# A change to a kernel

A Trainium2 kernel in raw Bass. Each change is traced through the code before it is run; then its result is given, and at the end why.

## The inputs

From the reference program:

~~~python
D_MODEL = 1024
BATCH = 1
SEQ = 256
DEPTH = 2
CHUNK = 64
N_MIXERS = 2
LRU_WIDTH = D_MODEL
LRU_BLOCKS = 8
LRU_BLOCK = LRU_WIDTH // LRU_BLOCKS
CONV_WIDTH = 4
LRU_C = 8.0
FOX_HEADS = 16
FOX_HEAD_DIM = D_MODEL // FOX_HEADS
Q_BLOCK = 2 * CHUNK
D_FF = 7 * D_MODEL // 2
N_EXPERTS = 8
TOP_K = 2
RMS_EPS = 1e-6
N_LRU = (DEPTH + 1) // 2
N_FOX = DEPTH // 2
N_DENSE = (DEPTH + 1) // 2
N_MOE = DEPTH // 2
kernel_name = "hybrid_rglru_fox_moe_trunk"
_drawn_inputs = setup_inputs
def setup_inputs(seed: int = 0) -> dict:
    key = jax.random.key(seed)
    ks = jax.random.split(key, 24)
    f32 = jnp.float32
    nrm = lambda k, shape, s: jax.random.normal(k, shape, f32) * s
    D = D_MODEL
    u = jax.random.uniform(ks[8], (N_LRU, LRU_WIDTH), f32, minval=0.9, maxval=0.999)
    a0 = u ** (1.0 / LRU_C)
    log_lambda = jnp.log(a0) - jnp.log1p(-a0)
    return {
        "x": nrm(ks[0], (BATCH, SEQ, D), 1.0),
        "norm_mix": 1.0 + nrm(ks[1], (DEPTH, D), 0.01),
        "norm_ffn": 1.0 + nrm(ks[2], (DEPTH, D), 0.01),
        "lru_w_in": nrm(ks[3], (N_LRU, D, 2 * LRU_WIDTH), D ** -0.5),
        "lru_conv_w": nrm(ks[4], (N_LRU, CONV_WIDTH, LRU_WIDTH), CONV_WIDTH ** -0.5),
        "lru_conv_b": nrm(ks[5], (N_LRU, LRU_WIDTH), 0.01),
        "lru_w_a": nrm(ks[6], (N_LRU, LRU_BLOCKS, LRU_BLOCK, LRU_BLOCK), LRU_BLOCK ** -0.5),
        "lru_b_a": nrm(ks[7], (N_LRU, LRU_WIDTH), 0.01),
        "lru_w_x": nrm(ks[9], (N_LRU, LRU_BLOCKS, LRU_BLOCK, LRU_BLOCK), LRU_BLOCK ** -0.5),
        "lru_b_x": nrm(ks[10], (N_LRU, LRU_WIDTH), 0.01),
        "lru_log_lambda": log_lambda,
        "lru_w_out": nrm(ks[11], (N_LRU, LRU_WIDTH, D), LRU_WIDTH ** -0.5),
        "fox_w_in": nrm(ks[12], (N_FOX, D, 4 * D + FOX_HEADS), D ** -0.5),
        "fox_b_f": jax.random.uniform(ks[13], (N_FOX, FOX_HEADS), f32, minval=1.0, maxval=6.0),
        "fox_q_gain": 1.0 + nrm(ks[14], (N_FOX, FOX_HEAD_DIM), 0.01),
        "fox_k_gain": 1.0 + nrm(ks[15], (N_FOX, FOX_HEAD_DIM), 0.01),
        "fox_w_out": nrm(ks[16], (N_FOX, D, D), D ** -0.5),
        "ffn_w_gate": nrm(ks[17], (N_DENSE, D, D_FF), D ** -0.5),
        "ffn_w_up": nrm(ks[18], (N_DENSE, D, D_FF), D ** -0.5),
        "ffn_w_down": nrm(ks[19], (N_DENSE, D_FF, D), D_FF ** -0.5),
        "moe_router": nrm(ks[20], (N_MOE, D, N_EXPERTS), D ** -0.5),
        "moe_w_gate": nrm(ks[21], (N_MOE, N_EXPERTS, D, D_FF), D ** -0.5),
        "moe_w_up": nrm(ks[22], (N_MOE, N_EXPERTS, D, D_FF), D ** -0.5),
        "moe_w_down": nrm(ks[23], (N_MOE, N_EXPERTS, D_FF, D), D_FF ** -0.5),
    }
def setup_inputs(seed=0):
    import zlib
    import numpy as np
    out = dict(_drawn_inputs(seed))
    spreads = {}
    factors = {'lru_b_a': 8.0, 'lru_b_x': 4.031, 'fox_q_gain': 4.012, 'fox_k_gain': 4.042}
    for name, (base, spread) in spreads.items():
        noise = np.random.default_rng([zlib.crc32(name.encode()), seed]).standard_normal(out[name].shape)
        drawn = base * np.exp(spread * noise) if base else spread * noise
        out[name] = __import__('jax').numpy.asarray(drawn.astype(out[name].dtype))
    for name, factor in factors.items():
        out[name] = (out[name] * factor).astype(out[name].dtype)
    return out
~~~

## The kernel

This version passes the check below. Parts that the changes do not touch are left out, as marked.

~~~python
from contextlib import ExitStack
import concourse.bass as bass
from concourse import mybir
P = 128
D = 1024
KT = D // P
T = 256
TT = T // P
F = 3584
CW = 512
UK = 4
FC = F // CW
H = 16
HD = D // H
E = 8
# ... lines 16 to 23 left out
FFN_UNITS = FC * 6
N_IN = 8
N_FFN = N_IN + 4
N_FOX = N_FFN + FFN_UNITS
# ... lines 28 to 37 left out
def base(c):
    return 0 if c == 0 else 4 + 6 * (c - 1)
def down(c):
    return base(c + 1) + 4 if c < FC - 1 else FFN_UNITS - 2
PAIRS = 4
PAIR_W = [2 * CW, 2 * CW, 2 * CW, CW]
PAIR_U = [w // CW * 2 for w in PAIR_W]
def group_table(jobs):
# ... lines 46 to 54 left out
    for p in range(PAIRS):
        steps = range(PAIR_U[p])
# ... lines 57 to 96 left out
def hybrid_trunk(nc, x, norm_mix, norm_ffn, lru_w_in, lru_conv_w, lru_conv_b, lru_w_a, lru_b_a, lru_w_x, lru_b_x,
                 lru_log_lambda, lru_w_out, fox_w_in, fox_b_f, fox_q_gain, fox_k_gain, fox_w_out, ffn_w_gate,
                 ffn_w_up, ffn_w_down, moe_router, moe_w_gate, moe_w_up, moe_w_down, out):
    with ExitStack() as ctx:
        def sem(name):
            return ctx.enter_context(nc.semaphore(name))
        def sb(name, shape, dt=F32, where=None):
            return (where or ctx).enter_context(nc.sbuf_tensor(name, shape, dt))
        ps = ctx.enter_context(nc.psum_tensor("ps", [P, 8, CW], F32))
# ... lines 106 to 108 left out
        X = sb("X", [P, TT, D])
# ... lines 110 to 117 left out
        hT_hi = sb("hT_hi", [P, KT, T], F32R)
        hT_lo = sb("hT_lo", [P, KT, T], F32R)
        ident = sb("ident", [P, P])
# ... lines 121 to 134 left out
        rstd = sb("rstd", [P, 8])
        mhalf = sb("mhalf", [P, H])
        PAR_CONVW, PAR_CONVB, PAR_BA, PAR_BX, PAR_LAM, PAR_MIX, PAR_FFN = 0, 32, 40, 48, 56, 64, 80
# ... lines 138 to 149 left out
        rw2 = sb("rw2", [P, KT, 2 * E], F32R)
# ... lines 151 to 154 left out
        with ExitStack() as a1:
            xpad = sb("xpad", [P, KT, CONV - 1 + T], where=a1)
            xc = sb("xc", [P, KT, T], where=a1)
            rg = sb("rg", [P, KT, T], where=a1)
            gi = sb("gi", [P, KT, T], where=a1)
            av = sb("av", [P, KT, T], where=a1)
            yb = sb("yb", [P, KT, T], where=a1)
# ... lines 162 to 168 stand in the diff
            qT_hi = sb("qT_hi", [P, KT, T], F32R, where=a3)
            qT_lo = sb("qT_lo", [P, KT, T], F32R, where=a3)
            V_hi = sb("V_hi", [P, TT, D], F32R, where=a3)
            V_lo = sb("V_lo", [P, TT, D], F32R, where=a3)
            pT_hi = sb("pT_hi", [P, 2, 4, P], F32R, where=a3)
            pT_lo = sb("pT_lo", [P, 2, 4, P], F32R, where=a3)
            with ExitStack() as k3:
                kT_hi = sb("kT_hi", [P, KT, T], F32R, where=k3)
                kT_lo = sb("kT_lo", [P, KT, T], F32R, where=k3)
# ... lines 178 to 213 left out
        early = [rows3[:, 0:UK * CW], early_b[:]]
        hTf_hi, hTf_lo = (h[:].rearrange("p k t -> p (k t)") for h in (hT_hi, hT_lo))
        xg_hi, xg_lo = (h[:, 0:D].rearrange("p (k s) -> p k s", s=P) for h in (hTf_hi, hTf_lo))
        y_hi = (hTf_hi[:, D:2 * D], yl_hi[:])
        y_lo = (hTf_lo[:, D:2 * D], yl_lo[:])
# ... lines 219 to 224 stand in the diff
        lo_done = sem("lo_done")
        used = sem("used")
        x_in, par_in, wax_in, small_in, gb_in = (sem(s) for s in ("x_in", "par_in", "wax_in", "small_in", "gb_in"))
        consts, pow_done, gx_done = sem("consts"), sem("pow_done"), sem("gx_done")
        par_T, xn_T, gate_r, gate_i, f_mm, f_cum, f_T, qk_T, scored, probs_T, pv_done, o_T, routed, slotted = (
            sem(s) for s in ("par_T", "xn_T", "gate_r", "gate_i", "f_mm", "f_cum", "f_T", "qk_T", "scored",
                             "probs_T", "pv_done", "o_T", "routed", "slotted"))
        sumsq, h_hi, lam_exp, small_hi, xp_in, gelu, sig_r, sig_i, a_exp, th_done, mult_done, z_hi = (
            sem(s) for s in ("sumsq", "h_hi", "lam_exp", "small_hi", "xp_in", "gelu", "sig_r", "sig_i", "a_exp",
                             "th_done", "mult_done", "z_hi"))
        f_silu, f_ahi, squared, f_exp, fT_hi_done, qk_hi, v_hi, g_sig, exped, pT_hi_done, o_hi, w_exp, hn_hi_done = (
            sem(s) for s in ("f_silu", "f_ahi", "squared", "f_exp", "fT_hi_done", "qk_hi", "v_hi", "g_sig",
                             "exped", "pT_hi_done", "o_hi", "w_exp", "hn_hi_done"))
        chain, par_done, ms_done, xn_done, h_lo, conv_done, lam_neg, lam_done, small_lo, m2_done, z_done, z_lo = (
            sem(s) for s in ("chain", "par_done", "ms_done", "xn_done", "h_lo", "conv_done", "lam_neg", "lam_done",
                             "small_lo", "m2_done", "z_done", "z_lo"))
        x_done, f_act, f_alo, f_neg, f_log, f_negF, fT_lo_done, ssq_done, qn_done, qk_lo, v_lo, nmax = (
            sem(s) for s in ("x_done", "f_act", "f_alo", "f_neg", "f_log", "f_negF", "fT_lo_done", "ssq_done",
                             "qn_done", "qk_lo", "v_lo", "nmax"))
        pT_lo_done, o_done, o_lo, hn_done, hn_lo_done, picked, w_diff, blocks, zeros, edges, qkg_done, const_r = (
            sem(s) for s in ("pT_lo_done", "o_done", "o_lo", "hn_done", "hn_lo_done", "picked", "w_diff", "blocks",
                             "zeros", "edges", "qkg_done", "const_r"))
        m_T, m_TS, m_gat = (sem(s) for s in ("m_T", "m_TS", "m_gat"))
        m_scat = [sem(f"m_scat{j}") for j in range(2)]
        m_yhi, m_silu, m_thi, m_ST, m_xh = (sem(s) for s in ("m_yhi", "m_silu", "m_thi", "m_ST", "m_xh"))
        m_ylo, m_acc, m_act, m_tlo, m_S, m_xl, m_col, m_fin = (
# ... lines 251 to 257 stand in the diff
        def swiglu_units(gate, up, dn):
# ... lines 259 to 265 stand in the diff
        def front_units():
            for col in (2, 3, 0, 1):
                for rows in (0, UK):
                    yield lru_w_in[0], rows, col
            for col in (0, 1):
                for rows in (0, UK):
                    yield lru_w_out[0], rows, col
            yield from swiglu_units(ffn_w_gate[0], ffn_w_up[0], ffn_w_down[0])
# ... lines 274 to 288 left out
        def _(sp):
            for t in range(TT):
                sp.dma_start(X[:, t], x[0, t * P:(t + 1) * P, :]).then_inc(x_in, 16)
            for load in par_loads[4:]:
                sp.dma_start(*load).then_inc(par_in2, 16)
# ... lines 294 to 348 left out
        def _(pool):
# ... lines 350 to 383 left out
            for cc in range(4):
                pool.wait_ge(ssq_done, 2 * cc + 2)
                pool.tensor_tensor(ssq[:, 2], ssq[:, 1], mhalf[:], ALU.pow).then_inc(pow_done, 1)
                pool.wait_ge(pow_done, 3 + 2 * cc + 1)
                pool.tensor_tensor(ssq[:, 2].rearrange("p (t h) -> p t h", t=TT),
                                   ssq[:, 2].rearrange("p (t h) -> p t h", t=TT),
                                   rstd[:, 4:6].unsqueeze(2).to_broadcast([P, TT, 8]), ALU.mult).then_inc(pow_done, 1)
            pool.wait_ge(o_T, 4)
            pool.dma_start(gb[:], norm_ffn[1].partition_broadcast(P)).then_inc(gb_in, 16)
            pool.wait_ge(x_done, 6)
# ... lines 394 to 398 left out
        def _(act):
            nxt = [0]
            def hi_to(n, group=None):
                first = 0 if group is None else group.m0
                last = N_MOE + LR - 1 if group is None else first + group.jobs * FFN_UNITS - 1
                while first + nxt[0] <= min(first + n, last):
                    m = first + nxt[0]
                    n_early = early_at(m, group)
                    if n_early is not None:
                        src = early[n_early]
                        act.wait_ge(early_in[n_early], 16)
                    else:
                        pos = raw_place(m, group)[0]
                        src = raw[:, pos % RR]
                        act.wait_ge(landed[pos % RR], (group or FIRST_H).landed(pos))
                    if m >= HR:
                        act.wait_ge(used, (group or FIRST_H).units(m - HR + 1 - (group or FIRST_H).m0))
# ... lines 416 to 435 stand in the diff
            act.wait_ge(x_in, 32)
            squares(0)
            hi_to(0)
            act.wait_ge(par_done, 1)
# ... lines 440 to 443 left out
            for ch in range(2):
                hi_to(2 * ch + 3)
                act.wait_ge(used, 2 * ch + 2)
                for i in range(2):
                    bank = 4 + 2 * ch + i
                    nc.scalar.activation(xpad[:, 4 * ch + 2 * i:4 * ch + 2 * i + 2, CONV - 1:],
                                         ps[:, bank].rearrange("p (c t) -> p c t", t=T), ACT.Copy).then_inc(xp_in, 1)
# ... lines 451 to 459 left out
            act.wait_ge(sig_r, KT)
            for c in range(KT):
                nc.scalar.activation(av[:, c], rg[:, c], ACT.Exp, scale=lt[:, 4, c:c + 1]).then_inc(a_exp, 1)
                nc.scalar.activation(rg[:, c], rg[:, c], ACT.Tanh, scale=lt[:, 5, c:c + 1]).then_inc(th_done, 1)
# ... lines 464 to 468 left out
            for ch in range(2):
                act.wait_ge(used, 2 * ch + 6)
                nc.scalar.activation(yb[:, 4 * ch:4 * ch + 4].rearrange("p c t -> p (c t)"),
                                     ps[:, 2 * ch:2 * ch + 2].rearrange("p b n -> p (b n)"),
                                     ACT.Gelu_apprx_tanh).then_inc(gelu, 1)
            for g in range(2):
                act.wait_ge(z_done, g + 1)
# ... lines 476 to 502 stand in the diff
                bank = 2 * (cc % 4)
                hi_to(m + 2)
                act.wait_ge(used, m + 1)
                both = ps[:, bank:bank + 2].rearrange("p b n -> p (b n)")
                if cc < 4:
# ... lines 508 to 514 stand in the diff
                        nc.scalar.activation(V_hi[:, t, 0:CW], ps[:, bank + t], ACT.Copy,
                                             scale=rstd[:, 4 + t:5 + t]).then_inc(v_hi, 1)
                if cc == 0:
                    act.wait_ge(f_neg, 1)
                    nc.scalar.activation(fx[:, 2], fx[:, 1], ACT.Exp).then_inc(f_exp, 1)
                if cc == 4:
                    act.wait_ge(f_T, 1)
                    nc.scalar.activation(nFT[0:H, :], ps[0:H, 4, 0:T], ACT.Copy).then_inc(fT_hi_done, 1)
                if 1 <= cc <= 4:
# ... lines 524 to 526 left out
                    nc.scalar.activation(dst.rearrange("p c t -> p (c t)"),
                                         ps[:, 2 * q:2 * q + 2].rearrange("p b n -> p (b n)"), ACT.Copy,
                                         scale=qkg[:, q // 2:q // 2 + 1]).then_inc(qk_hi, 1)
# ... lines 530 to 557 left out
            def outputs_T_hi(*rounds):
                for r in rounds:
                    act.wait_ge(o_T, r + 1)
                    nc.scalar.activation(qT_hi[:, 2 * r:2 * r + 2].rearrange("p k t -> p (k t)"), ps[:, O_BANKS[r]],
                                         ACT.Copy).then_inc(o_hi, 1)
# ... lines 563 to 580 left out
            probs_hi(9, 10)
            outputs_T_hi(0, 1)
            hi_to(N_FOXOUT + 1)
            probs_hi(11)
# ... lines 585 to 593 stand in the diff
                act.wait_ge(hn_done, t + 1)
                nc.scalar.activation(hn_hi[:, t], hn[:, t], ACT.Copy).then_inc(hn_hi_done, 1)
            act.wait_ge(w_diff, 1)
            nc.scalar.activation(tv[:, 3], tv[:, 2], ACT.Exp).then_inc(w_exp, 1)
# ... lines 598 to 601 left out
            def gathered_hi(group):
                act.wait_ge(m_gat, group.nth(1, 2))
                if group.jobs == 1:
                    nc.scalar.activation(xg_hi[:].rearrange("p k s -> p (k s)"), both(4), ACT.Copy).then_inc(m_xh, 1)
                else:
                    nc.scalar.activation(xg_hi[:], pair_view()[:, :, 0:P], ACT.Copy)
                    nc.scalar.activation(xl[:, :, 0:HD], pair_view()[:, :, P:P + HD], ACT.Copy).then_inc(m_xh, 1)
            def gathered_lo(group):
                act.wait_ge(m_gat, group.nth(2, 2))
                if group.jobs == 1:
                    nc.scalar.activation(xg_lo[:].rearrange("p k s -> p (k s)"), both(6), ACT.Copy).then_inc(m_xl, 1)
                else:
                    nc.scalar.activation(xg_lo[:], pair_view()[:, :, 0:P], ACT.Copy)
                    nc.scalar.activation(xl[:, :, HD:P], pair_view()[:, :, P:P + HD], ACT.Copy).then_inc(m_xl, 1)
            def y_to_hi(job, done, weighed):
                act.wait_ge(used, done)
# ... lines 618 to 620 left out
            def silu(group, p):
                act.wait_ge(used, group.units(group.unit("G", 0, p, -1) + 1))
                nc.scalar.activation(gt[:, 0:PAIR_W[p]], both(4, PAIR_W[p]), ACT.Silu).then_inc(m_silu, 1)
# ... lines 624 to 726 left out
        def _(pe):
            mm = nc.tensor.matmul
            def tokens_unit(m, b, src, k0, tiles, dst, first, last, steps=range(UK)):
                pe.wait_ge(lo_done, at(m + 1, FFN_UNITS, b))
                for k in steps:
                    for t in range(tiles):
                        hi, lo = src(k0 + k, t)
                        mm(dst(t), hi, whi[:, m % HR, k * CW:(k + 1) * CW], start=first and k == 0, stop=False)
                        mm(dst(t), hi, wlo[:, m % LR, k * CW:(k + 1) * CW], start=False, stop=False)
                        ins = mm(dst(t), lo, whi[:, m % HR, k * CW:(k + 1) * CW], start=False, stop=last and k == UK - 1)
                    if k == UK - 1:
                        ins.then_inc(used, 1)
            def weights_unit(m, bank, half):
                pe.wait_ge(lo_done, m + 1)
                for c in range(4):
                    dst = ps[:, bank + c // 2, (c % 2) * T:(c % 2 + 1) * T]
                    for k in range(UK):
                        kk = half * UK + k
                        wh, wl = (w[:, m % n, k * CW + c * P:k * CW + (c + 1) * P] for w, n in ((whi, HR), (wlo, LR)))
                        mm(dst, wh, hT_hi[:, kk], start=half == 0 and k == 0 and c % 2 == 0, stop=False,
                           skip_group_check=True)
                        mm(dst, wh, hT_lo[:, kk], start=False, stop=False, skip_group_check=True)
                        ins = mm(dst, wl, hT_hi[:, kk], start=False, stop=half == 1 and k == UK - 1,
                                 skip_group_check=True)
                ins.then_inc(used, 1)
            def transposes(src, done, banks=(0, 1, 2, 3), k0=0):
                for n, bank in enumerate(banks):
                    for k in range(2):
                        for t in range(TT):
                            ins = nc.tensor.transpose(ps[:, bank, k * T + t * P:k * T + (t + 1) * P],
                                                      src(t, k0 + 2 * n + k), ident[:])
# ... lines 758 to 767 stand in the diff
            pe.wait_ge(par_in, 16 * 4)
            pe.wait_ge(par_in2, 16 * 3)
            nc.tensor.transpose(ps[:, 7, 0:96], par_rows[:], ident[0:96, 0:96]).then_inc(par_T, 1)
            pe.wait_ge(xn_done, 2)
            transposes(of_xn, xn_T)
            def lru_gates(ch):
                for g, (bank0, done, read) in enumerate(((4, gate_r, sig_r), (6, gate_i, sig_i))):
                    for i in range(4):
# ... lines 776 to 780 left out
                        mm(ps[:, bank0 + i // 2, (i % 2) * T:(i % 2 + 1) * T], wax[:, g, c], xc[:, c],
                           start=i % 2 == 0, stop=True, skip_group_check=True).then_inc(done, 1)
            for n in range(8):
                if n < 2:
                    pe.wait_ge(h_lo, 4 * n + 4)
                if n == 0:
                    pe.wait_ge(par_done, 1)
                weights_unit(n, (4, 6, 0, 2)[n // 2], n % 2)
# ... lines 789 to 791 left out
                    for ch in range(2):
                        lru_gates(ch)
            for i in range(4):
                if i < 2:
# ... lines 796 to 826 stand in the diff
                for c in range(4):
                    for t in range(TT):
                        ins = nc.tensor.transpose(ps[:, 2 * q + c // 2, (c % 2) * T + t * P:(c % 2) * T + (t + 1) * P],
                                                  src[:, t, c * P:(c + 1) * P], ident[:])
                ins.then_inc(qk_T, 1)
            for cc in range(5):
                if cc == 3:
                    pe.wait_ge(f_negF, 1)
                if cc >= 4:
                    pe.wait_ge(qk_lo, cc - 3)
# ... lines 837 to 844 stand in the diff
                        for k in range(KT):
                            hi, lo = of_hT(k, t)
                            for n, a in enumerate((hi, lo)):
                                ins = mm(ps[:, 7, t * 2 * H:(t + 1) * 2 * H], a, wf2[:, k],
                                         start=t == 0 and k == 0 and n == 0, stop=k == KT - 1 and n == 1,
                                         skip_group_check=True)
                    ins.then_inc(f_mm, 1)
                if cc == 1:
# ... lines 853 to 855 left out
                    mm(ps[:, 7, 64 + H:64 + 2 * H], upper[:], fx[:, 7, 1], start=False, stop=True,
                       skip_group_check=True).then_inc(f_cum, 1)
# ... lines 858 to 864 left out
            def scores(i):
                s, p = i // 2, i % 2
                rows = slice(p * HD, (p + 1) * HD)
                for qt in range(TT):
                    for part in range(1 + qt):
# ... lines 870 to 876 left out
                        mm(ps[:, bank].rearrange("p (j k) -> p j k", k=w), ident_r[:],
                           mask_r[:, T - w:T].unsqueeze(1).to_broadcast([P, CW // w, w]), start=False, stop=False,
                           skip_group_check=True)
                        for n, j in enumerate(js):
# ... lines 881 to 883 left out
                            mm(dst, qT_hi[rows, c, qs], kT_hi[rows, c, 0:w], start=False, stop=False,
                               skip_group_check=True)
                            mm(dst, qT_hi[rows, c, qs], kT_lo[rows, c, 0:w], start=False, stop=False,
                               skip_group_check=True)
                            ins = mm(dst, qT_lo[rows, c, qs], kT_hi[rows, c, 0:w], start=False, stop=True,
                                     skip_group_check=True)
# ... lines 890 to 898 left out
            def values(*rounds):
                for r in rounds:
# ... lines 901 to 903 left out
                    for a in range(4):
# ... lines 905 to 909 left out
                        mm(dst, pT_hi[:, r % 2, a], V_hi[:, kt, vs], start=r % 3 == 0 and a == 0, stop=False,
                           skip_group_check=True)
                        mm(dst, pT_hi[:, r % 2, a], V_lo[:, kt, vs], start=False, stop=False, skip_group_check=True)
                        ins = mm(dst, pT_lo[:, r % 2, a], V_hi[:, kt, vs], start=False, stop=kt == qt,
                                 skip_group_check=True)
# ... lines 915 to 920 left out
            def out_unit(n, *steps):
                pe.wait_ge(o_lo, 2 * (n // 2) + 2)
                tokens_unit(N_FOXOUT + n, None,
                            lambda k, t: (qT_hi[:, k, t * P:(t + 1) * P], qT_lo[:, k, t * P:(t + 1) * P]),
                            UK * (n // 2), TT, lambda t: ps[:, X_BANKS[n % 2] + t], n // 2 == 0, n // 2 == 1,
                            steps or range(UK))
# ... lines 927 to 976 left out
            values(11)
            out_unit(0)
            out_unit(1, 0, 1)
            pe.wait_ge(o_done, 32)
# ... lines 981 to 997 stand in the diff
                       stop=True)
            keep_busy(12)
            pe.wait_ge(picked, 1)
            sel = tk[:, 9]
            mm(ps[:, 7, 32:32 + E], upper[:], sel[:, 0], start=True, stop=True, skip_group_check=True)
            mm(ps[:, 7, 40:40 + E], ones[:], sel[:, 0], start=False, stop=False, skip_group_check=True)
            mm(ps[:, 7, 40:40 + E], upper[:], sel[:, 1], start=False, stop=True, skip_group_check=True)
            mm(ps[:, 7, 64:64 + E], ones[:], sel[:, 0], start=False, stop=False, skip_group_check=True)
            mm(ps[:, 7, 64:64 + E], ones[:], sel[:, 1], start=False, stop=True,
               skip_group_check=True).then_inc(slotted, 1)
# ... lines 1008 to 1048 left out
            def light_sum(group, kind, p):
                copied, summed = (l_gcopy, l_gsum) if kind == "G" else (l_ucopy, l_usum)
                pe.wait_ge(copied, group.light(p + 1, PAIRS))
                for h in range(PAIR_W[p] // CW):
                    ins = mm(ps[:, 6 + h], shift[HD:P], gl_lo[:, h * CW:(h + 1) * CW], start=False, stop=True,
                             skip_group_check=True)
                ins.then_inc(summed, 1)
            def heavy_unit(group, i, src, bank, first, last):
# ... lines 1057 to 1059 left out
                for k in range(tiles):
                    hi, lo = src(k)
# ... lines 1062 to 1218 left out
        def _(dve):
# ... lines 1220 to 1225 left out
            def lo_to(n, group=None):
                first = 0 if group is None else group.m0
                last = N_MOE + LR - 1 if group is None else first + group.jobs * FFN_UNITS - 1
                while first + nxt[0] <= min(first + n, last):
                    m = first + nxt[0]
                    dve.wait_ge(hi_done, m + 1 if group is None else group.units(nxt[0] + 1))
                    n_early = early_at(m, group)
                    src = raw[:, raw_place(m, group)[0] % RR] if n_early is None else early[n_early]
                    if m >= LR:
                        dve.wait_ge(used, m - LR + 1 if group is None else group.units(nxt[0] - LR + 1))
                    nc.vector.tensor_tensor(wlo[:, m % LR], src, whi[:, m % HR].bitcast(F32),
                                            ALU.subtract).then_inc(lo_done, 1)
                    nxt[0] += 1
            def mean_squares(r):
                nc.vector.tensor_tensor_reduce(xn[:, 1], X[:, 1], X[:, 1], 1.0, 0.0, ALU.mult, ALU.add,
                                               ss[:, 2 * r + 1:2 * r + 2]).then_inc(sumsq_v, 1)
                dve.wait_ge(sumsq, r + 1)
                dve.wait_ge(sumsq_v, r + 1)
# ... lines 1244 to 1250 stand in the diff
                else:
                    nc.vector.scalar_tensor_tensor(out=m, in0=ssh[:, r % 2, 1], scalar=1.0 / D, in1=m, op0=ALU.mult,
                                                   op1=ALU.add).then_inc(ms_done, 1)
            def normalise(r, count):
                dve.wait_ge(pow_done, count)
# ... lines 1256 to 1265 stand in the diff
            def log1p(y, tmp):
                den, s, s2 = tmp
                link(nc.vector.tensor_scalar(den, y, 2.0, None, ALU.add))
                link(nc.vector.reciprocal(den, den))
# ... lines 1270 to 1277 left out
            def add_to_x(bank, j):
                xj = X[:, :, j * CW:(j + 1) * CW]
                nc.vector.tensor_tensor(xj, ps[:, bank:bank + 2], xj, ALU.add).then_inc(x_done, 1)
# ... lines 1281 to 1301 left out
            for ch in range(2):
                lo_to(2 * ch + 3)
                cs = range(4 * ch, 4 * ch + 4)
                for w in range(CONV):
                    for c in cs:
                        src = xpad[:, c, w:w + T]
                        scale = par[:, PAR_CONVW + 8 * w + c:PAR_CONVW + 8 * w + c + 1]
# ... lines 1309 to 1349 left out
            nc.vector.tensor_copy(ident_r[:], ident[:]).then_inc(const_r, 1)
            nc.vector.tensor_tensor(head_row[:], ident[:, 0:H], ident[:, 32:32 + H], ALU.add).then_inc(const_r, 1)
            nc.vector.tensor_copy(mask_r[:], mask[:]).then_inc(const_r, 1)
            nc.vector.tensor_copy(shift[HD:P, 0:HD], ident[HD:P, HD:P]).then_inc(const_r, 1)
            nc.vector.tensor_copy(shift[HD:P, HD:P], ident[HD:P, 0:HD]).then_inc(const_r, 1)
# ... lines 1355 to 1358 left out
            for j in range(2):
                lo_to(N_IN + 2 * j + 3)
                dve.wait_ge(used, N_IN + 2 * j + 2)
                add_to_x(2 * j, j)
                if j == 0:
                    dve.wait_ge(small_hi, 2)
                    nc.vector.tensor_tensor(wf2[:, :, H:], wf[:], wf2[:, :, 0:H].bitcast(F32), ALU.subtract
# ... lines 1366 to 1389 stand in the diff
                for t in range(TT):
                    ins = nc.vector.scalar_tensor_tensor(out=V_lo[:, t, cols], in0=ps[:, bank + t],
                                                         scalar=rstd[:, 4 + t:5 + t],
# ... lines 1393 to 1399 stand in the diff
            link(nc.vector.tensor_tensor(rms2, rstd[:, 4:6], rstd[:, 4:6], ALU.mult))
            link(nc.vector.tensor_scalar(rms2, rms2, 1.0 / HD, None, ALU.mult))
            for cc in range(5):
                m = N_FOX + 2 * cc + 1
                bank = 2 * (cc % 4)
                lo_to(m + 2)
                if cc < 4:
                    dve.wait_ge(squared, cc + 1)
                    nc.vector.tensor_reduce(ssq[:, 0], junk[:].rearrange("p (h d) -> p h d", d=HD), AX_X, ALU.add
                                            ).then_inc(ssq_done, 1)
                    dve.wait_ge(ssq_done, 2 * cc + 1)
# ... lines 1411 to 1417 left out
                if cc < 4:
                    dve.wait_ge(pow_done, 3 + 2 * cc + 2)
# ... lines 1420 to 1448 left out
                if 1 <= cc <= 4:
                    q = cc - 1
                    hi, lo = (a[:, 4 * (q % 2):4 * (q % 2) + 4].rearrange("p c t -> p (c t)")
# ... lines 1452 to 1486 left out
            def outputs_T_lo(*rounds):
                for r in rounds:
                    dve.wait_ge(o_hi, r + 1)
                    nc.vector.tensor_tensor(qT_lo[:, 2 * r:2 * r + 2].rearrange("p k t -> p (k t)"), ps[:, O_BANKS[r]],
                                            qT_hi[:, 2 * r:2 * r + 2].rearrange("p k t -> p (k t)").bitcast(F32),
                                            ALU.subtract).then_inc(o_lo, 1)
# ... lines 1493 to 1511 left out
            lo_to(N_FOXOUT + 1)
            probs_lo(11)
            outputs(2)
            outputs(3)
            lo_to(N_FOXOUT + 3)
            outputs_T_lo(2, 3)
            for j in range(2):
# ... lines 1519 to 1530 stand in the diff
            dve.wait_ge(routed, 1)
            dve.wait_ge(pow_done, 12)
            halves = ps[:, 7, 0:TT * 2 * E].rearrange("p (t h e) -> p t h e", t=TT, h=2)
            for t in range(TT):
                ins = nc.vector.tensor_scalar(tk[:, 10, t], halves[:, t, 0], rstd[:, 6 + t:7 + t], None, ALU.mult)
            link(ins)
            for t in range(TT):
                ins = nc.vector.scalar_tensor_tensor(out=tk[:, 0, t], in0=halves[:, t, 1], scalar=rstd[:, 6 + t:7 + t],
# ... lines 1539 to 1553 left out
            nc.vector.tensor_tensor(tv[:, 2], tv[:, 1], tv[:, 0], ALU.subtract).then_inc(w_diff, 1)
# ... lines 1555 to 1750 left out
~~~

## The check

Each version is built for the chip and then run in the instruction-level simulator with its race detector on. The run must end, and the outputs must be finite and agree with the reference within bounds. A version can fail by a data race, a semaphore race, a deadlock, NaN or inf, wrong values, a read of memory that it has not written, or a refusal by the build. The simulator fills memory that was never written with NaN and refuses most reads of bytes that still belong to an earlier tile.

## Change 1, to the kernel above

~~~diff
--- before.py
+++ after.py
@@ -162,7 +162,7 @@
             wax = yb[:].rearrange("p k t -> p (k t)").rearrange("p (g c j) -> p g c j", g=2, c=KT)
             lt = sb("lt", [P, 6, 8], where=a1)
         with ExitStack() as a2:
-            sil = sb("sil", [P, 4, T], where=a2)
+            sil = sb("sil", [P, TT, CW], where=a2)
             fT_hi = sb("fT_hi", [P, 2, 4, T], F32R, where=a2)
             fT_lo = sb("fT_lo", [P, 2, 4, T], F32R, where=a2)
         with ExitStack() as a3:
@@ -219,6 +219,8 @@
         gl_lo = gl_r[HD:P]
         O_BANKS = (1, 2, 6, 7)
         X_BANKS = (1, 4)
+        T_BANK0 = (0, 4, 0, 0)
+        LEFT, RIGHT = range(UK), range(UK, KT)
         T_BANK = {"H": (2, 2), "HL": (0, 4)}
         landed = [sem(f"landed{i}") for i in range(RR)]
         hi_done = sem("hi_done")
@@ -251,7 +253,7 @@
             sem(s) for s in ("m_ylo", "m_acc", "m_act", "m_tlo", "m_S", "m_xl", "m_col", "m_fin"))
         l_gcopy, l_gsum, l_silu, l_ucopy, l_usum, l_act, l_T, l_thi, l_tlo = (
             sem(s) for s in ("l_gcopy", "l_gsum", "l_silu", "l_ucopy", "l_usum", "l_act", "l_T", "l_thi", "l_tlo"))
-        out_done, sumsq_v, par_in2 = sem("out_done"), sem("sumsq_v"), sem("par_in2")
+        out_done, sumsq_v, par_in2, ff_T = sem("out_done"), sem("sumsq_v"), sem("par_in2"), sem("ff_T")
         early_in = [sem(f"early_in{i}") for i in range(len(EARLY))]
         def unit_of(w, rows, col):
             return w[rows * P:(rows + UK) * P, col * CW:(col + 1) * CW].rearrange("(k p) n -> p k n", p=P)
@@ -259,7 +261,10 @@
             def d(c):
                 return [(dn, c * UK, j) for j in range(2)]
             for c in range(FC):
-                yield from [(gate, 0, c), (gate, UK, c), (up, 0, c), (up, UK, c)]
+                if c:
+                    yield from [(gate, 0, c), (gate, UK, c), (up, 0, c), (up, UK, c)]
+                else:
+                    yield from [(gate, 0, c), (up, 0, c), (gate, UK, c), (up, UK, c)]
                 if c:
                     yield from d(c - 1)
             yield from d(FC - 1)
@@ -416,20 +421,18 @@
                     nc.scalar.activation(whi[:, m % HR], src, ACT.Copy).then_inc(hi_done, 1)
                     nxt[0] += 1
             def squares(r):
-                if r:
-                    act.wait_ge(sumsq, r)
                 nc.scalar.activation(junk[:], X[:, 0, :], ACT.Square, accum_out=ss[:, 2 * r:2 * r + 1]
                                      ).then_inc(sumsq, 1)
             def stream_squares(r, half):
                 for t in range(TT):
                     act.wait_ge(x_done, 2 * r - 1 + half)
-                    act.wait_ge(sumsq, 4 * r - 6 + 2 * half + t)
+                    act.wait_ge(sumsq, 4 * r - 3 + 2 * half + t)
                     nc.scalar.activation(junk[:, 0:CW], X[:, t, half * CW:(half + 1) * CW], ACT.Square,
                                          accum_out=ssh[:, r % 2, half, t:t + 1]).then_inc(sumsq, 1)
-            def transposed_hi(r):
-                for k in range(KT):
+            def transposed_hi(r, ks=range(KT)):
+                for k in ks:
                     act.wait_ge(xn_T, 4 * r + k // 2 + 1)
-                    nc.scalar.activation(hT_hi[:, k], ps[:, k // 2, (k % 2) * T:(k % 2 + 1) * T], ACT.Copy,
+                    nc.scalar.activation(hT_hi[:, k], ps[:, T_BANK0[r] + k // 2, (k % 2) * T:(k % 2 + 1) * T], ACT.Copy,
                                          scale=par[:, GAIN[r] + k:GAIN[r] + k + 1]).then_inc(h_hi, 1)
             for load in par_loads[0:4]:
                 act.dma_start(*load).then_inc(par_in, 16)
@@ -476,27 +479,34 @@
                 nc.scalar.activation(hT_hi[:, 4 * g:4 * g + 4], yb[:, 4 * g:4 * g + 4], ACT.Copy).then_inc(z_hi, 1)
                 if g == 0:
                     hi_to(9)
-            hi_to(N_FFN)
+            hi_to(N_FFN - 1)
             act.wait_ge(small_in, 16 * 7)
             nc.scalar.activation(wf2[:, :, 0:H], wf[:], ACT.Copy).then_inc(small_hi, 1)
             nc.scalar.activation(rw2[:, :, 0:E], rw[:], ACT.Copy).then_inc(small_hi, 1)
+            hi_to(N_FFN)
+            stream_squares(1, 0)
             hi_to(N_FFN + 1)
-            act.wait_ge(x_done, 2)
-            squares(1)
-            transposed_hi(1)
+            transposed_hi(1, LEFT)
+            hi_to(N_FFN + 2)
+            stream_squares(1, 1)
+            transposed_hi(1, RIGHT)
+            act.wait_ge(pow_done, 2)
             for c in range(FC):
-                hi_to(N_FFN + base(c) + 3)
-                act.wait_ge(used, N_FFN + base(c) + 2)
+                hi_to(N_FFN + base(c) + (4 if c else 5))
+                act.wait_ge(used, N_FFN + base(c) + (2 if c else 3))
                 if c:
-                    act.wait_ge(f_alo, c)
-                nc.scalar.activation(sil[:].rearrange("p c t -> p (c t)"),
-                                     ps[:, 0:2].rearrange("p b n -> p (b n)"), ACT.Silu).then_inc(f_silu, 1)
-                hi_to(N_FFN + base(c) + 6)
-                act.wait_ge(f_act, c + 1)
-                nc.scalar.activation(fT_hi[:, c % 2], sil[:], ACT.Copy).then_inc(f_ahi, 1)
+                    act.wait_ge(ff_T, c)
+                for t in range(TT):
+                    nc.scalar.activation(sil[:, t], ps[:, t], ACT.Silu, scale=rstd[:, 2 + t:3 + t]).then_inc(f_silu, 1)
+                hi_to(N_FFN + base(c) + 7)
+                act.wait_ge(ff_T, c + 1)
+                nc.scalar.activation(fT_hi[:, c % 2].rearrange("p c t -> p (c t)"),
+                                     ps[:, 2:4].rearrange("p b n -> p (b n)"), ACT.Copy).then_inc(f_ahi, 1)
             hi_to(N_FOX + 1)
+            transposed_hi(2, LEFT)
             stream_squares(2, 0)
-            transposed_hi(2)
+            hi_to(N_FOX + 2)
+            transposed_hi(2, RIGHT)
             stream_squares(2, 1)
             for cc in range(5):
                 m = N_FOX + 2 * cc + 1
@@ -508,7 +518,7 @@
                     if cc:
                         act.wait_ge(ssq_done, 2 * cc)
                     else:
-                        act.wait_ge(sumsq, 6)
+                        act.wait_ge(sumsq, 9)
                     nc.scalar.activation(junk[:], both, ACT.Square).then_inc(squared, 1)
                 else:
                     for t in range(TT):
@@ -585,9 +595,10 @@
             gate_sigmoid(1)
             hi_to(N_FOXOUT + 3)
             outputs_T_hi(2, 3)
+            transposed_hi(3, LEFT)
             hi_to(N_MOE + 1)
             stream_squares(3, 0)
-            transposed_hi(3)
+            transposed_hi(3, RIGHT)
             stream_squares(3, 1)
             hi_to(N_MOE + 2)
             for t in range(TT):
@@ -758,10 +769,10 @@
                     ins.then_inc(done, 1)
             def of_xn(t, k):
                 return xn[:, t, k * P:(k + 1) * P]
-            def stream_transposes(count):
-                for half in range(2):
-                    pe.wait_ge(x_done, count + half)
-                    transposes(lambda t, k: X[:, t, k * P:(k + 1) * P], xn_T, (2 * half, 2 * half + 1), UK * half)
+            def stream_transposes(r, half):
+                pe.wait_ge(x_done, 2 * r - 1 + half)
+                bank = T_BANK0[r] + 2 * half
+                transposes(lambda t, k: X[:, t, k * P:(k + 1) * P], xn_T, (bank, bank + 1), UK * half)
             def of_hT(k, t):
                 return hT_hi[:, k, t * P:(t + 1) * P], hT_lo[:, k, t * P:(t + 1) * P]
             pe.wait_ge(consts, 9)
@@ -796,31 +807,47 @@
                     pe.wait_ge(z_lo, i + 1)
                 tokens_unit(N_IN + i, None, of_hT, UK * (i % 2), TT, lambda t: ps[:, 2 * (i // 2) + t],
                             i % 2 == 0, i % 2 == 1)
-            pe.wait_ge(xn_done, 4)
-            transposes(of_xn, xn_T)
-            def ffn_down(c):
-                pe.wait_ge(f_alo, c + 1)
-                for j in range(2):
-                    tokens_unit(N_FFN + down(c) + j, None,
-                                lambda k, t: (fT_hi[:, c % 2, k, t * P:(t + 1) * P],
-                                              fT_lo[:, c % 2, k, t * P:(t + 1) * P]),
-                                0, TT, lambda t: ps[:, 4 + 2 * j + t], c == 0, c == FC - 1)
-            for c in range(FC):
+                if i == 2:
+                    stream_transposes(1, 0)
+            def ffn_half(n, bank, half):
+                tokens_unit(n, None, of_hT, UK * half, TT, lambda t: ps[:, bank + t], half == 0, half == 1)
+            def ffn_transposes(c):
+                pe.wait_ge(f_act, 2 * c + 2)
+                for k in range(UK):
+                    for t in range(TT):
+                        ins = nc.tensor.transpose(ps[:, 2 + k // 2, (k % 2) * T + t * P:(k % 2) * T + (t + 1) * P],
+                                                  sil[:, t, k * P:(k + 1) * P], ident[:])
+                ins.then_inc(ff_T, 1)
+            def ffn_down(c, j, steps=range(UK)):
+                tokens_unit(N_FFN + down(c) + j, None,
+                            lambda k, t: (fT_hi[:, c % 2, k, t * P:(t + 1) * P],
+                                          fT_lo[:, c % 2, k, t * P:(t + 1) * P]),
+                            0, TT, lambda t: ps[:, 4 + 2 * j + t], c == 0, c == FC - 1, steps)
+            pe.wait_ge(h_lo, 12)
+            ffn_half(N_FFN, 0, 0)
+            stream_transposes(1, 1)
+            ffn_half(N_FFN + 1, 2, 0)
+            pe.wait_ge(h_lo, 16)
+            ffn_half(N_FFN + 2, 0, 1)
+            ffn_half(N_FFN + 3, 2, 1)
+            for c in range(1, FC):
                 n = N_FFN + base(c)
+                pe.wait_ge(f_silu, 2 * c)
+                ffn_half(n, 0, 0)
+                if c == 1:
+                    ffn_transposes(0)
+                ffn_half(n + 1, 0, 1)
+                pe.wait_ge(f_alo, c)
                 for half in range(2):
-                    if c == 0:
-                        pe.wait_ge(h_lo, 8 + 4 * half + 4)
-                    elif half == 0:
-                        pe.wait_ge(f_silu, c)
-                    weights_unit(n + half, 0, half)
-                if c:
-                    pe.wait_ge(f_act, c)
-                for half in range(2):
-                    weights_unit(n + 2 + half, 2, half)
-                if c:
-                    ffn_down(c - 1)
-            ffn_down(FC - 1)
-            stream_transposes(3)
+                    ffn_half(n + 2 + half, 2, half)
+                ffn_down(c - 1, 0)
+                ffn_transposes(c)
+                ffn_down(c - 1, 1)
+            pe.wait_ge(f_alo, FC)
+            ffn_down(FC - 1, 0)
+            ffn_down(FC - 1, 1, (0, 1))
+            stream_transposes(2, 0)
+            ffn_down(FC - 1, 1, (2, 3))
             def qk_transposes(q):
                 pe.wait_ge(qn_done, q + 1)
                 src = xn[:, q % 2].rearrange("p (t n) -> p t n", t=TT)
@@ -837,8 +864,11 @@
                 for half in range(2):
                     if cc == 0:
                         pe.wait_ge(h_lo, 16 + 4 * half + 4)
-                    tokens_unit(N_FOX + 2 * cc + half, None, of_hT, UK * half, TT,
-                                lambda t: ps[:, 2 * (cc % 4) + t], half == 0, half == 1)
+                    for steps in ((0, 1), (2, 3)):
+                        tokens_unit(N_FOX + 2 * cc + half, None, of_hT, UK * half, TT,
+                                    lambda t: ps[:, 2 * (cc % 4) + t], half == 0, half == 1, steps)
+                        if cc == 0 and half == 0 and steps[0] == 0:
+                            stream_transposes(2, 1)
                 if cc == 0:
                     pe.wait_ge(small_lo, 2)
                     for t in range(TT):
@@ -981,17 +1011,22 @@
             transposes(gated, o_T, O_BANKS[2:4], UK)
             out_unit(1, 2, 3)
             out_unit(2)
-            out_unit(3)
-            stream_transposes(5)
-            for k in range(KT):
-                pe.wait_ge(h_lo, 24 + k + 1)
-                for t in range(TT):
-                    hi, lo = of_hT(k, t)
-                    for n, a in enumerate((hi, lo)):
-                        ins = mm(ps[:, 7, t * 2 * E:(t + 1) * 2 * E], a, rw2[:, k],
-                                 start=t == 0 and k == 0 and n == 0, stop=k == KT - 1 and n == 1,
-                                 skip_group_check=True)
-            ins.then_inc(routed, 1)
+            def router(ks):
+                for k in ks:
+                    pe.wait_ge(h_lo, 24 + k + 1)
+                    for t in range(TT):
+                        hi, lo = of_hT(k, t)
+                        for n, a in enumerate((hi, lo)):
+                            ins = mm(ps[:, 7, t * 2 * E:(t + 1) * 2 * E], a, rw2[:, k],
+                                     start=t == 0 and k == 0 and n == 0, stop=k == KT - 1 and n == 1,
+                                     skip_group_check=True)
+                return ins
+            out_unit(3, 0, 1)
+            stream_transposes(3, 0)
+            out_unit(3, 2, 3)
+            router(LEFT)
+            stream_transposes(3, 1)
+            router(RIGHT).then_inc(routed, 1)
             def keep_busy(count):
                 for n in range(count):
                     mm(ps[:, 4 + n % 2], ident_r[:], hT_hi[:, 0:2].rearrange("p k t -> p (k t)"), start=True,
@@ -1244,7 +1279,7 @@
                 nc.vector.tensor_scalar(ms[:, 2 * r:2 * r + 2], ss[:, 2 * r:2 * r + 2], 1.0 / D, EPS, ALU.mult, ALU.add
                                         ).then_inc(ms_done, 1)
             def stream_mean_squares(r, half):
-                dve.wait_ge(sumsq, 4 * r - 4 + 2 * half)
+                dve.wait_ge(sumsq, 4 * r - 1 + 2 * half)
                 m = ms[:, 2 * r:2 * r + 2]
                 if half == 0:
                     link(nc.vector.tensor_scalar(m, ssh[:, r % 2, 0], 1.0 / D, EPS, ALU.mult, ALU.add))
@@ -1256,10 +1291,11 @@
                 for t in range(TT):
                     nc.vector.tensor_scalar(xn[:, t], X[:, t], rstd[:, 2 * r + t:2 * r + t + 1], None, ALU.mult
                                             ).then_inc(xn_done, 1)
-            def transposed_lo(r):
-                for k in range(KT):
+            def transposed_lo(r, ks=range(KT)):
+                for k in ks:
                     dve.wait_ge(h_hi, 8 * r + 2 * (k // 2) + 2)
-                    nc.vector.scalar_tensor_tensor(out=hT_lo[:, k], in0=ps[:, k // 2, (k % 2) * T:(k % 2 + 1) * T],
+                    nc.vector.scalar_tensor_tensor(out=hT_lo[:, k],
+                                                   in0=ps[:, T_BANK0[r] + k // 2, (k % 2) * T:(k % 2 + 1) * T],
                                                    scalar=par[:, GAIN[r] + k:GAIN[r] + k + 1],
                                                    in1=hT_hi[:, k].bitcast(F32), op0=ALU.mult, op1=ALU.subtract
                                                    ).then_inc(h_lo, 1)
@@ -1366,24 +1402,33 @@
                                             ).then_inc(small_lo, 1)
                     nc.vector.tensor_tensor(rw2[:, :, E:], rw[:], rw2[:, :, 0:E].bitcast(F32), ALU.subtract
                                             ).then_inc(small_lo, 1)
-            dve.wait_ge(x_done, 2)
-            mean_squares(1)
-            normalise(1, 2)
-            transposed_lo(1)
+                    stream_mean_squares(1, 0)
+                    lo_to(N_FFN)
+                    transposed_lo(1, LEFT)
+            stream_mean_squares(1, 1)
+            lo_to(N_FFN + 2)
+            transposed_lo(1, RIGHT)
+            dve.wait_ge(pow_done, 2)
             for c in range(FC):
                 lo_to(N_FFN + base(c) + 5)
                 dve.wait_ge(used, N_FFN + base(c) + 4)
-                dve.wait_ge(f_silu, c + 1)
-                nc.vector.tensor_tensor(sil[:].rearrange("p c t -> p (c t)"), sil[:].rearrange("p c t -> p (c t)"),
-                                        ps[:, 2:4].rearrange("p b n -> p (b n)"), ALU.mult).then_inc(f_act, 1)
+                dve.wait_ge(f_silu, 2 * c + 2)
+                for t in range(TT):
+                    nc.vector.scalar_tensor_tensor(out=sil[:, t], in0=ps[:, 2 + t], scalar=rstd[:, 2 + t:3 + t],
+                                                   in1=sil[:, t], op0=ALU.mult, op1=ALU.mult).then_inc(f_act, 1)
                 lo_to(N_FFN + base(c) + 6)
                 dve.wait_ge(f_ahi, c + 1)
-                nc.vector.tensor_tensor(fT_lo[:, c % 2], sil[:], fT_hi[:, c % 2].bitcast(F32), ALU.subtract
+                nc.vector.tensor_tensor(fT_lo[:, c % 2].rearrange("p c t -> p (c t)"),
+                                        ps[:, 2:4].rearrange("p b n -> p (b n)"),
+                                        fT_hi[:, c % 2].rearrange("p c t -> p (c t)").bitcast(F32), ALU.subtract
                                         ).then_inc(f_alo, 1)
-            for j in range(2):
-                lo_to(N_FOX + j)
-                dve.wait_ge(used, N_FOX - 1 + j)
-                add_to_x(4 + 2 * j, j)
+            lo_to(N_FOX)
+            dve.wait_ge(used, N_FOX - 1)
+            add_to_x(4, 0)
+            transposed_lo(2, LEFT)
+            lo_to(N_FOX + 1)
+            dve.wait_ge(used, N_FOX)
+            add_to_x(6, 1)
             def values_to_lo(half, bank):
                 dve.wait_ge(v_hi, 2 * half + 2)
                 cols = slice(half * CW, (half + 1) * CW)
@@ -1393,7 +1438,7 @@
                                                          in1=V_hi[:, t, cols].bitcast(F32), op0=ALU.mult,
                                                          op1=ALU.subtract)
                 ins.then_inc(v_lo, 1)
-            transposed_lo(2)
+            transposed_lo(2, RIGHT)
             stream_mean_squares(2, 0)
             stream_mean_squares(2, 1)
             dve.wait_ge(pow_done, 3)
@@ -1519,12 +1564,14 @@
                 lo_to(N_MOE + j)
                 dve.wait_ge(used, N_FOXOUT + j + 3)
                 add_to_x(X_BANKS[j], j)
+                if j == 0:
+                    transposed_lo(3, LEFT)
+                    stream_mean_squares(3, 0)
             rank = tk[:, 1]
             for t in range(TT):
                 ins = nc.vector.tensor_scalar(rank[:, t], iota[:, 0:E], -1.0, float(E + 1), ALU.mult, ALU.add)
             link(ins)
-            stream_mean_squares(3, 0)
-            transposed_lo(3)
+            transposed_lo(3, RIGHT)
             stream_mean_squares(3, 1)
             def bc(a):
                 return a.unsqueeze(2).to_broadcast([P, TT, E])
~~~

### Trace

1. Hunks in order.
- `sil` becomes [P, TT, CW], the same 4 KiB per partition.
- `T_BANK0 = (0, 4, 0, 0)`, `LEFT`, `RIGHT` and semaphore `ff_T` are added.
- `swiglu_units` yields c=0 as gate0, up0, gate4, up4.
- ACT: `squares` loses a wait, `stream_squares` and `transposed_hi` get new counts and banks, and the FFN loop is rewritten. `transposed_hi(3, LEFT)` now stands before `hi_to(N_MOE + 1)`.
- PE: `stream_transposes(r, half)`, a token-major FFN with `ffn_transposes`, split steps at cc=0, a split router, and `out_unit(3)` split in two.
- DVE: `stream_mean_squares` count, `transposed_lo` by halves, the FFN loop, and `add_to_x` interleaved with the halves for r=1, 2, 3.

2. `sumsq` counts. `squares(0)` gives 1. `stream_squares(1, ·)` waits 1, 2, 3, 4 and ends at 5; r=2 waits 5 to 8 and ends at 9; r=3 waits 9 to 12. `stream_mean_squares` waits `4 * r - 1 + 2 * half`: 3 and 5, then 7 and 9, then 11 and 13. The cc=0 wait of 9 agrees. `ssh[:, r % 2]` uses slots 1, 0, 1; r=3 reuses the slot of r=1 long after its read. These counts close.

3. Does the r=1 LEFT half overwrite `hT` while the LRU output units read it? Units i=0..3 read k halves 0, 4, 0, 4. `stream_transposes(1, 0)` comes after i=2, so only k 4..7 is still read, and LEFT writes k 0..3. PE matmuls complete in program order, as the Trainium skill's TensorE page states, so `xn_T` 5 and 6 imply unit i=2 is finished. RIGHT transposes come after i=3. Banks 4..7 last held the LRU gates, whose readers precede z. Closed.

4. Do the r=1 waits close a cycle? With N_FFN=12, PE after unit 10 waits `x_done` 1. DVE reaches it after `lo_to(11)`, needing `hi_done` 12, which ACT supplies with `hi_to(N_FFN - 1)` before any wait on `x_done`. Then ACT does `hi_to(12)` and `stream_squares(1, 0)`, and DVE `stream_mean_squares(1, 0)`, `lo_to(12)`, `transposed_lo(1, LEFT)`. Unit 12 needs `lo_done` 13: present. PE then waits `x_done` 2; DVE needs `lo_to(13)`, and ACT has run `hi_to(13)` before `transposed_hi(1, LEFT)`. No cycle there.

5. FFN loop, first trip. ACT waits `used` 15 (units 12, 13, 14), so gate banks 0 and 1 are complete, and `f_silu` becomes 2. DVE waits `used` 16 and `f_silu` 2, multiplies banks 2 and 3 by `sil` (one PSUM tensor input), giving `f_act` 2. PE runs unit 16 after `f_silu` 2, then transposes `sil` into banks 2 and 3 after `f_act` 2. ACT copies after `ff_T` 1, DVE subtracts after `f_ahi` 1, and PE waits `f_alo` 1 before units 18 and 19 rewrite banks 2 and 3. The next Silu waits `ff_T` 1, so `sil` is free.

6. Middle and last trips. For c=1, unit 20 is `ffn_down(0, 0)`, needing `lo_done` 21; DVE's `lo_to(21)` converts unit 20 without needing `f_act` 4. Unit 21's hi half comes in `hi_to(23)`, after ACT's Silu, which needs only `used` 18 and `ff_T` 1. Slot `c % 2` of `fT_hi` at c=2 is rewritten after `ff_T` 3, issued behind both downs of c=0. For c=6, base is 34: gates 46, 47, ups 48, 49, downs of c=5 at 50, 51, downs of c=6 at 52, 53, so N_FOX=54. Down groups start at c=0 on banks 4..7 after `h_lo` 16, so the r=1 reads of those banks are over. The loop closes.

7. r=2. PE issues half of unit 53 and waits `x_done` 3. DVE gives it after `lo_to(N_FOX)`, which waits `hi_done` 55 for m=54. ACT runs `hi_to(N_FOX + 1)` before `transposed_hi(2, LEFT)`, so 55 is supplied without `xn_T`. The `used` count of 53 needed by `add_to_x(4, 0)` is met by unit 52. RIGHT goes to banks 2 and 3 while unit 54 accumulates in 0 and 1; cc=1 rewrites 2 and 3 after `h_lo` 24. This order holds.

8. r=3: does the same hold? ACT order printed:
`hi_to(N_FOXOUT + 3)`, `outputs_T_hi(2, 3)`, `transposed_hi(3, LEFT)`, `hi_to(N_MOE + 1)`.
DVE order: `lo_to(N_FOXOUT + 3)`, `outputs_T_lo(2, 3)`, then j=0: `lo_to(N_MOE + j)`, `dve.wait_ge(used, N_FOXOUT + j + 3)`, `add_to_x(X_BANKS[j], j)`.
PE order: `out_unit(2)`, `out_unit(3, 0, 1)`, `stream_transposes(3, 0)`, `out_unit(3, 2, 3)`.

The four output units occupy `N_FOXOUT + n`, n=0..3, so N_MOE is at least N_FOXOUT+4. The definition is left out, but a mixture unit cannot share an index with unit N_FOXOUT+3.

9. Follow the waits.
- `lo_to(N_MOE)` reaches m=N_MOE, inside the cap `N_MOE + LR - 1`, and executes `dve.wait_ge(hi_done, m + 1 ...)`, so N_MOE+1.
- `hi_to(N_FOXOUT + 3)` stops at m=N_FOXOUT+3, so `hi_done` is at most N_FOXOUT+4, that is at most N_MOE. The missing increment is in `hi_to(N_MOE + 1)`.
- ACT gets there only past `act.wait_ge(xn_T, 4 * r + k // 2 + 1)`, which is 13 for r=3, k=0. Earlier rounds give 4 each, 12 in all.
- The thirteenth comes from `stream_transposes(3, 0)`, which first executes `pe.wait_ge(x_done, 2 * r - 1 + half)`, that is 5.
- `x_done` is 4 after the FFN; the fifth increment is `add_to_x(X_BANKS[0], 0)`, behind `lo_to(N_MOE)` on DVE.

10. Does anything cut the cycle? The printed `hi_to` calls rise only to N_FOXOUT+1 and N_FOXOUT+3 before this point, and the function only advances a counter. Early buffers change the source, not `hi_done`. The queues are program-ordered and each wait is on its own engine's path. Before the change ACT ran `hi_to(N_MOE + 1)` ahead of every r=3 wait on `x_done` or `xn_T`. Nothing printed breaks the ring.

11. The remaining r=3 places: bank 1 is read by `add_to_x(1, 0)` before the transposes rewrite it, and router banks are unchanged. They add no earlier fault.

12. Weighing: the rounds before the last one close, and no race or unwritten read was found in them. At the last round ACT is expected to wait on PE, PE on DVE and DVE on ACT, on every schedule, so the forecast is a deadlock.

Verdict before the run: it deadlocks (chance of passing: 4 in 100).

### Result

The version deadlocked.

~~~text
DeadlockException: Deadlock detected!
simulate(): machine quiescent with 29 timeline(s) still parked — deadlock:
  core 0 I-11046: parked on SemWait { wait: SyncWait { sync_type: semaphore, id: 106, ant_name: Some("hi_done"), wait_mode: sem_ge_imm, wait_value: Some(75), wait_reg: None }, receive_overhead_ns: 11 }
  core 0 I-1721: parked on SemWait { wait: SyncWait { sync_type: semaphore, id: 168, ant_name: Some("x_done"), wait_mode: sem_ge_imm, wait_value: Some(6), wait_reg: None }, receive_overhead_ns: 35 }
  core 0 I-216: parked on SemWait { wait: SyncWait { sync_type: semaphore, id: 107, ant_name: Some("lo_done"), wait_mode: sem_ge_imm, wait_value: Some(75), wait_reg: None }, receive_overhead_ns: 0 }
  core 0 I-2256: parked on SemWait { wait: SyncWait { sync_type: semaphore, id: 118, ant_name: Some("xn_T"), wait_mode: sem_ge_imm, wait_value: Some(13), wait_reg: None }, receive_overhead_ns: 8 }
[cut]
~~~

## Trying a fix

Step 9 found it: `hi_done` 75 is DVE's `lo_to(N_MOE)`, so N_MOE is 74, and `xn_T` 13 is ACT's `transposed_hi(3, LEFT)`. `x_done` 6 fits Pool's printed wait; PE's wait for 5 is in the cut part. ACT must convert unit 74 before waiting.

~~~diff
--- before.py
+++ after.py
@@ -596,6 +596,6 @@
             hi_to(N_FOXOUT + 3)
             outputs_T_hi(2, 3)
+            hi_to(N_MOE + 1)
             transposed_hi(3, LEFT)
-            hi_to(N_MOE + 1)
             stream_squares(3, 0)
             transposed_hi(3, RIGHT)
~~~

ACT now raises `hi_done` to 75 before its wait for `xn_T` 13, so DVE can add the first half and PE can transpose it. Unit 75 is converted there too, which serves `lo_to(N_MOE + 1)` before `x_done` 6, as in round 2. No count or buffer changes. `sumsq` 11 still follows `x_done` 5. Most of the left-out mixture code never ran in this version, so a hidden later fault is the main risk. Chance of passing: 88 in 100.

The patched version passed the check.

The run confirms that the swap cures the fault: the check passes, though the patched version was not run on a chip. The swap puts unit N_MOE + 1 ahead of the LEFT copies as well, where the ring needed only unit N_MOE. That both units have landed and find a free slot of `whi` at that point rests on left-out lines, SP's loads and the value of `HR`; the passing run bears it out. No other place needs mending. "so N_MOE is 74" guesses at a left-out definition: 74 is the unit that DVE waited for. That PE was parked at 5 is inferred.

## Why change 1 failed

The deciding rule is the code's own: each engine runs its stream in order, so a count that another engine needs must not stand behind a wait that can be met only after that engine has passed its own wait for the count. Before the change, ACT's `hi_to(N_MOE + 1)` came ahead of the round's waits and protected DVE's `lo_to`. A chip would hang too: the Trainium skill's debugging page lists unsatisfiable semaphore waits as a cause of hangs.

The trace in hindsight. The forecast was right, and steps 8 to 10 decided it. Step 1 is loose in one place: the diff splits the steps at every cc, and only `stream_transposes(2, 1)` is limited to cc=0.

Step 8 rested on a left-out definition, N_MOE at least N_FOXOUT+4, and the park fits it. Step 10 rested on no unseen line breaking the ring, which the failing run settles. Steps 2 to 7 closed the earlier rounds, and the patched version keeps those lines and passes. No second fault showed.

To carry over. When a wait is moved or added ahead of increments on one engine, check which increments now follow it, and trace whether the producer of the awaited value needs one of them, itself or through other engines.
